# A change to a kernel

A Trainium2 kernel in Tile. Each change is traced through the code before it is run; then its result is given, and at the end why.

## The inputs

From the reference program:

~~~python
D_MODEL = 1024
BATCH = 1
SEQ = 256
DEPTH = 1
PLE_DIM = 256
SGU_CHUNK = 128
SGU_GROUPS = 8
SGU_WIDTH = D_MODEL
SGU_GROUP_DIM = SGU_WIDTH // SGU_GROUPS
ATT_HEADS = 16
HEAD_DIM = 64
ATT_WIDTH = ATT_HEADS * HEAD_DIM
MOBA_BLOCK = 256
MOBA_TOPK = 3
Q_CHUNK = 64
REL_BUCKETS = 32
REL_MAX_DIST = 1024
D_FF = 4 * D_MODEL
EPS = 1e-6
SPLITS = (SGU_WIDTH, SGU_WIDTH, ATT_WIDTH, ATT_WIDTH, ATT_WIDTH, D_MODEL, D_MODEL)
IN_COLS = sum(SPLITS)
_gather_blocks = jax.vmap(jax.vmap(lambda blocks, idx: blocks[idx]))
SSD_HEAD_DIM = 64
D_SSD = D_MODEL
SSD_HEADS = D_SSD // SSD_HEAD_DIM
SSD_GROUPS = 2
SSD_STATE = 128
CONV_K = 4
SSD_CHUNK = 128
CONV_CH = D_SSD + 2 * SSD_GROUPS * SSD_STATE
ATTN_HEAD_DIM = 64
D_ATTN = D_MODEL
ATTN_Q_HEADS = D_ATTN // ATTN_HEAD_DIM
ATTN_KV_HEADS = 2
Q_PER_KV = ATTN_Q_HEADS // ATTN_KV_HEADS
D_KV = ATTN_KV_HEADS * ATTN_HEAD_DIM
WINDOW = 128
ATTN_SCALE = ATTN_HEAD_DIM ** -0.5
D_MIX = D_SSD + D_ATTN
MOE_GROUPS = 8
TOP_K = 2
def setup_inputs(seed=0):
    out = dict(first_inputs(seed))
    for name, value in second_inputs(seed + 1).items():
        if name != "x":
            out[name + "_2"] = value
    return out
def setup_inputs(seed=0):
    import zlib
    import numpy as np
    out = dict(_drawn_inputs(seed))
    spreads = {}
    factors = {'ln_v_g': 3.988,
     'ln_v_b': 6.666,
     'norm_ple_g': 5.083,
     'conv_b_2': 2.727,
     'd_skip_2': 6.491,
     'ssd_norm_2': 3.778,
     'attn_sinks_2': 5.111,
     'attn_norm_2': 2.793,
     'norm_ffn_2': 4.178,
     'norm_final_2': 2.818}
    for name, (base, spread) in spreads.items():
        noise = np.random.default_rng([zlib.crc32(name.encode()), seed]).standard_normal(out[name].shape)
        drawn = base * np.exp(spread * noise) if base else spread * noise
        out[name] = __import__('jax').numpy.asarray(drawn.astype(out[name].dtype))
    for name, factor in factors.items():
        out[name] = (out[name] * factor).astype(out[name].dtype)
    return out
~~~

## The kernel

This version passes the check below. Parts that the changes do not touch are left out, as marked.

~~~python
from contextlib import ExitStack
from itertools import islice
import concourse.bass as bass
import concourse.tile as tile
from concourse import mybir
from concourse._compat import with_exitstack
from concourse.masks import make_identity
F32 = mybir.dt.float32
F32R = mybir.dt.float32r
I32 = mybir.dt.int32
AF = mybir.ActivationFunctionType
OP = mybir.AluOpType
AX = mybir.AxisListType
PSUM = bass.MemoryType.PSUM
DRAM = bass.MemoryType.DRAM
P = 128
S = 256
NT = 2
D = 1024
KD = D // P
EPS = 1e-6
NEG = -1e30
H = 16
HD = 64
BUCKETS = 32
BIASW = 384
@with_exitstack
def mega(ctx, tc, a, out, dbg=None):
    nc = tc.nc
    a = {n: (v[0] if v.shape[0] == 1 and len(v.shape) > 1 else v) for n, v in a.items()}
    dbg = dbg or {}
    def dump(name, t):
        if name in dbg:
            nc.gpsimd.dma_start(dbg[name], t)
    def pool(stack, name, bufs=1, **kw):
        return stack.enter_context(tc.tile_pool(name=name, bufs=bufs, **kw))
    cst = pool(ctx, "cst")
    rawp = pool(ctx, "rawp", bufs=4)
    wp = pool(ctx, "wp", bufs=6)
    act = pool(ctx, "act")
    gp = pool(ctx, "gp", bufs=2)
    tt = pool(ctx, "tt")
    sm = pool(ctx, "sm", bufs=4)
    drp = pool(ctx, "drp", space=DRAM)
    acc = pool(ctx, "acc", bufs=5, space=PSUM)
    mm = pool(ctx, "mm", bufs=3, space=PSUM)
    def fence(ins, on):
        if on is not None:
            tc.add_manual_dep(ins.ins, on.ins.name, mybir.DependencyInfo(
                mybir.DependencyClass.NoSync, mybir.DependencyReason.DATA), reason="the other one goes first")
    last_pow, last_copy, sqs = [None], [None, None], {}
    def row(ap, n, name, p=gp, tag="g", eng=None):
        t = p.tile([P, n], F32, tag=tag, name=name)
        x = (eng or nc.gpsimd).dma_start(t, bass.AP(tensor=ap.tensor, offset=ap.offset, ap=[[0, P], [1, n]]))
        if p is cst or name in ("g_ln", "b_ln"):
            fence(x, last_pow[0])
        return t
    xres = act.tile([P, NT, D], F32, name="xres")
# ... lines 59 to 61 left out
    ident = cst.tile([P, P], F32, name="ident")
    make_identity(nc, ident)
    negh = cst.tile([P, 1], F32, name="negh")
    nc.gpsimd.memset(negh, -0.5)
    ones = cst.tile([P, P], F32, name="ones")
    nc.gpsimd.memset(ones, 1.0)
    tri = cst.tile([P, P], F32, name="tri")
    nc.gpsimd.affine_select(tri, ones, [[1, P]], OP.is_ge, 0.0, base=0, channel_multiplier=-1)
    gtm = cst.tile([P, P], F32, name="gtm")
    nc.gpsimd.affine_select(gtm, ones, [[-1, P]], OP.is_gt, 0.0, base=0, channel_multiplier=1)
    ltm = cst.tile([P, P], F32, name="ltm")
    nc.gpsimd.affine_select(ltm, ones, [[1, P]], OP.is_gt, 0.0, base=0, channel_multiplier=-1)
    ring, after, between, begun = [], [], [], []
    last_load = [None]
    def load(ap, shape, **kw):
        if ring:
            ring.append(ring.pop(0))
            raw = ring[-1][:, :shape[0] * shape[1]].rearrange("p (a b) -> p a b", a=shape[0])
        else:
            raw = rawp.tile([P] + shape, F32, tag="raw", name="raw")
        last_load[0] = nc.sync.dma_start(raw, ap, **kw)
        for _ in range(2 if begun and between else 0):
            nc.sync.dma_start(*between.pop(0))
        return raw
    def split(raw, shape, buf=None):
        hi, lo = buf or [wp.tile([P] + shape, F32R, tag="w" + x, name="w" + x) for x in ("hi", "lo")]
        both = [nc.scalar.copy(hi, raw), nc.vector.tensor_tensor(lo, raw, hi.bitcast(F32), op=OP.subtract)]
        on = after.pop() if after else None
        for x in both:
            fence(x, on)
        return hi, lo
    def mm3(ps, l, r, lsel, rsel, first, last):
        nc.tensor.matmul(ps, l[0][lsel], r[0][rsel], start=first, stop=False)
        nc.tensor.matmul(ps, l[0][lsel], r[1][rsel], start=False, stop=False)
        nc.tensor.matmul(ps, l[1][lsel], r[0][rsel], start=False, stop=last)
    def rms(src, dst, gain, n=D, inplace=False):
        ss = sm.tile([P, 1], F32, tag="ss", name="ss")
        sq = gp.tile([P, D], F32, tag="xn", name="sq") if inplace else dst
        nc.scalar.activation(sq, src, AF.Square, accum_out=ss)
        nc.vector.tensor_scalar(ss, ss, 1.0 / n, EPS, op0=OP.mult, op1=OP.add)
        rs = sm.tile([P, 1], F32, tag="rs", name="rs")
        last_pow[0] = nc.gpsimd.tensor_tensor(rs, ss, negh, op=OP.pow)
        nc.vector.scalar_tensor_tensor(dst, src, rs, gain, op0=OP.mult, op1=OP.mult)
    def split_ps(hi, lo, ps, scale=None):
        if scale is None:
            last_copy[0] = nc.scalar.copy(hi, ps)
            last_copy[1] = nc.vector.tensor_tensor(lo, ps, hi.bitcast(F32), op=OP.subtract)
            return last_copy[1]
        else:
            nc.scalar.mul(hi, ps, scale)
            nc.vector.scalar_tensor_tensor(lo, ps, scale, hi.bitcast(F32), op0=OP.mult, op1=OP.subtract)
    def to_t(src, hl, t, k0=0, n=KD, pp=(mm, "mm"), scale=None):
        for q in range(0, n, 4):
            w = min(4, n - q)
            ps = pp[0].tile([P, 4, P], F32, tag=pp[1], name="tps")
            for i in range(w):
                nc.tensor.transpose(ps[:, i, :], src[:, (q + i) * P:(q + i + 1) * P], ident)
            sl = (slice(None), slice(k0 + q, k0 + q + w), slice(t * P, (t + 1) * P))
            split_ps(hl[0][sl], hl[1][sl], ps[:, :w, :], scale)
    def hl_tile(p, shape, name):
        return (p.tile(shape, F32R, name=name + "hi", tag=name + "hi"),
                p.tile(shape, F32R, name=name + "lo", tag=name + "lo"))
    ts = lambda t: slice(t * P, (t + 1) * P)
    al = slice(None)
    def block_a(*args, **kw):
        for _ in steps_a(*args, **kw):
            pass
    def block_b(*args):
        for _ in steps_b(*args):
            pass
    def steps_a(hT, w, n0s, evac, spare=()):
# ... lines 133 to 140 left out
        for t in range(NT):
            for n, n0 in enumerate(n0s):
                ps = mm.tile([P, 512], F32, tag="mm", name="pa")
# ... lines 144 to 150 left out
    def steps_b(hT, ap, evac):
        raw = load(ap, [KD, 2 * P])
        ps = mm.tile([P, 2, S], F32, tag="mm", name="pb")
        for j in range(2):
            wt = split(raw[:, :, j * P:(j + 1) * P], [KD, P])
            for k in range(KD):
                mm3(ps[:, j, :], wt, hT, (al, k, al), (al, k, al), k == 0, k == KD - 1)
                if j == 1 and k == KD - 1:
                    evac(ps)
                yield 0.33
    def weave(crit, fill):
        with tc.manual_schedule(engines={mybir.EngineType.PE}):
            clock, wait = 0.0, [0.0] * len(crit)
            crit = list(crit)
            fine = lambda x: x() if callable(x) else x <= clock
            while fill or any(crit):
                for i, g in enumerate(crit):
                    if g and fine(wait[i]):
                        with soon():
                            r = next(g, None)
# ... lines 171 to 176 left out
                else:
# ... lines 178 to 182 left out
                    else:
                        clock = min([x for g, x in zip(crit, wait) if g and not callable(x)] or [clock])
    def rows_of(w, order=None):
        v = w.rearrange("(k p) n -> p k n", p=P)
        raw = None
        for kk in order or range(w.shape[0] // P):
            if kk % 2 == 0:
                raw = load(v[:, kk:kk + 2, :], [2, D])
            yield split(raw[:, kk % 2, :], [D])
    def accs(p=None, tag="acc"):
        p = p or acc
        return [[p.tile([P, 512], F32, tag=tag, name="po") for _ in range(2)] for _ in range(NT)]
    def row_mm(ps, l, wt, k, t, first, last, ns=range(2)):
        for n in ns:
            mm3(ps[t][n], l, wt, (al, k, ts(t)), (al, slice(n * 512, n * 512 + 512)), first, last)
# ... lines 198 to 200 left out
        held = []
# ... lines 202 to 215 left out
    def wide(name):
        return tuple(tt.tile([P, KD, S], F32R, tag=name + x, name=name + x) for x in ("hi", "lo"))
    hT = wide("hT")
    def normed(t, gain):
        xn = gp.tile([P, D], F32, tag="xn", name="xn")
        rms(xres[:, t, :], xn, gain)
        return xn
    cols = lambda n: slice(n * 512, (n + 1) * 512)
    def mean_sq(ss, n=D, eps=EPS):
        ms = sm.tile([P, 1], F32, tag="ss", name="ms")
        nc.vector.tensor_scalar(ms, ss[:, 0:1], 1.0 / n, eps, op0=OP.mult, op1=OP.add)
        nc.vector.scalar_tensor_tensor(ms, ss[:, 1:2], 1.0 / n, ms, op0=OP.mult, op1=OP.add)
        return ms
    def inv_root(ms):
        rs = sm.tile([P, 1], F32, tag="rs", name="rs")
        last_pow[0] = nc.gpsimd.tensor_tensor(rs, ms, negh, op=OP.pow)
        return rs
    def scaled(dst, src, rs, gain):
        for n in range(2):
            nc.vector.scalar_tensor_tensor(dst[:, cols(n)], src[:, cols(n)], rs, gain[:, cols(n)], op0=OP.mult, op1=OP.mult)
    def soon_t(xn, t):
        with soon():
            to_t(xn, hT, t, pp=(acc, "acc"))
    def add_res(t, n, ps):
        nc.vector.tensor_tensor(xres[:, t, cols(n)], xres[:, t, cols(n)], ps, op=OP.add)
    ps = acc.tile([P, 4, P], F32, tag="acc", name="warm")
# ... lines 242 to 251 left out
    def now():
        for f in later:
            f()
        later.clear()
# ... lines 256 to 258 left out
    qT = bp.tile([P, H // 2, S], F32, name="qT")
    kT = bp.tile([P, H // 2, S], F32, name="kT")
    vat = tt.tile([P, NT, D], F32, tag="atTlo", name="vat")
    w_in = a["w_in"]
    w_in_v = w_in.rearrange("(k p) n -> p k n", p=P)
    vs = bp.tile([P, NT, D], F32, name="vs")
    us = bp.tile([P, NT, D], F32, name="us")
    def bias():
        rbt = bp.tile([64, H], F32, name="rbt")
        nc.vector.memset(rbt[32:64, :], NEG)
        fence(nc.gpsimd.dma_start(rbt[0:BUCKETS, :], a["rel_bias"]), last_pow[0])
        hot = tp.tile([BUCKETS + 1, BIASW], F32, tag="s", name="hot")
        fence(nc.gpsimd.dma_start(hot, a["hot"]), last_pow[0])
        pbias = acc.tile([P, 512], F32, tag="acc", name="pbias")
        nc.tensor.matmul(pbias[:H, :BIASW], rbt[:BUCKETS + 1, :], hot, start=True, stop=True)
        brow = tp.tile([H, BIASW], F32, tag="pT", name="brow")
        nc.vector.tensor_copy(brow, pbias[:H, :BIASW])
        L, R = BIASW - 1, 16
        bdr = drp.tile([H, R, L], F32, name="bdr")
# ... lines 278 to 281 left out
    def spatial():
        wsg = gp.tile([P, 8, P], F32, tag="xn", name="wsg")
        nc.scalar.dma_start(wsg, a["w_sgu_spatial"].rearrange("g t s -> t g s"))
        for q in range(2):
            ps = acc.tile([P, 4, P], F32, tag="acc", name="wps")
            for i in range(4):
                nc.tensor.transpose(ps[:, i, :], wsg[:, 4 * q + i, :], ident)
            nc.vector.tensor_tensor(wsT[:, 4 * q:4 * q + 4, :], ps, tri[:, None, :].to_broadcast([P, 4, P]), op=OP.mult)
    W = bp.tile([P, H, S], F32, name="W")
    wsT = bp.tile([P, 8, P], F32, name="wsT")
# ... lines 292 to 298 left out
    bsr = tp.tile([8, P], F32, tag="sg", name="bsr")
    fence(nc.gpsimd.dma_start(bsr, a["b_sgu_spatial"]), last_pow[0])
    ps = acc.tile([P, 512], F32, tag="acc", name="bps")
    nc.tensor.transpose(ps[:, :8], bsr, ident[:8, :8])
    bsg = bp.tile([P, 8], F32, name="bsg")
# ... lines 304 to 306 left out
    for t in range(NT):
        st = sm.tile([P, 2, 6], F32, tag="st", name="st")
        for i in range(2):
            nc.vector.bn_stats(st[:, i, :], vs[:, t, i * 512:(i + 1) * 512])
        mv = sm.tile([P, 2], F32, tag="mv", name="mv")
        nc.vector.bn_aggr(mv, st)
        ve = sm.tile([P, 1], F32, tag="ss", name="ve")
        nc.vector.tensor_scalar(ve, mv[:, 1:2], EPS, None, op0=OP.add)
        rs = sm.tile([P, 1], F32, tag="rs", name="rs")
# ... lines 316 to 319 left out
        for q in range(2):
            ps = acc.tile([P, 4, P], F32, tag="acc", name="sps")
# ... lines 322 to 333 left out
    def ahead(gen):
        with soon():
            return next(gen, 0)
    def qk(i):
        for dst, n0 in ((qT, 2048), (kT, 3072)):
            yield from steps_b(hT, w_in_v[:, :, n0 + i * 256:n0 + (i + 1) * 256],
                               lambda ps: nc.vector.tensor_copy(dst[:, 2 * i:2 * i + 2, :], ps))
# ... lines 341 to 343 left out
    yb = tt.tile([P, NT, D], F32, tag="atThi", name="yb")
    lsum = bp.tile([P, NT, H], F32, name="lsum")
# ... lines 346 to 348 left out
    def attention():
        def scores(t, j0):
            kn = P * (t + 1)
            psc = [acc.tile([P, 2, S], F32, tag="acc", name="psc") for _ in range(2)]
# ... lines 353 to 357 left out
            for i in range(2):
                h0 = 2 * j0 + i
                s = tp.tile([P, 2, S], F32, name="s")
# ... lines 361 to 363 left out
                nm = sm.tile([P, 2], F32, tag="nm", name="nm")
# ... lines 365 to 371 left out
        def turn(t, s):
            pt = acc.tile([P, 4, P], F32, tag="acc", name="pt")
            for jj in range(2):
                for kt in range(t + 1):
                    nc.tensor.transpose(pt[:, jj * (t + 1) + kt, :], s[:, jj, ts(kt)], ident)
            pT = tp.tile([P, 4, P], F32, name="pT")
            nc.scalar.copy(pT[:, :2 * (t + 1), :], pt[:, :2 * (t + 1), :])
            return pT
        todo = [(t, half, jq) for half in range(2) for t in range(NT) for jq in range(2)]
        ss = scores(0, 0)
        yield 0.9, 3.5
        for u, (t, half, jq) in enumerate(todo):
            if jq == 0:
                pav = acc.tile([P, 8, HD], F32, tag="acc", name="pav")
# ... lines 386 to 401 left out
            if jq == 1:
                hs = slice(half * 8, half * 8 + 8)
                ri = sm.tile([P, 8], F32, tag="ri", name="ri")
# ... lines 405 to 410 left out
    sgb = bp.tile([P, NT, D], F32, tag="vs", name="sgb")
    def join(t, n):
        sl = cols(n)
        if ("y", t, n) in done and ("b", t, n) in done and ("m", t, n) not in done:
            done.add(("m", t, n))
            nc.vector.scalar_tensor_tensor(yb[:, t, sl], sgb[:, t, sl], 1.0, yb[:, t, sl], op0=OP.add, op1=OP.mult)
        if ("m", t, n) in done and ("a", t, n) in done:
            nc.vector.tensor_tensor(us[:, t, sl], us[:, t, sl], yb[:, t, sl], op=OP.add)
            done.add(("s", t, n))
    def gates():
# ... lines 421 to 424 left out
            def gate_b(n, t, ps):
                nc.scalar.activation(sgb[:, t, cols(i)], ps, AF.Tanh, scale=0.5)
                done.add(("b", t, i))
                with soon():
                    join(t, i)
            yield from steps_a(hT, w_in, [6144 + i * 512], gate_b)
        for i in range(2):
            def gate_a(n, t, ps):
                sg = tp.tile([P, 512], F32, name="sg")
                with soon():
                    nc.scalar.activation(sg, ps, AF.Tanh, scale=0.5)
                    nc.vector.scalar_tensor_tensor(us[:, t, cols(i)], sg, 1.0, us[:, t, cols(i)], op0=OP.add, op1=OP.mult)
                    done.add(("a", t, i))
                    join(t, i)
# ... lines 439 to 443 left out
    def merged():
        for n in range(2):
            for t in range(NT):
                yield 0.0, lambda: ("s", t, n) in done and ("a", t, 1) in done
                yield 0.0, 2.5
                to_t(us[:, t, cols(n)], hT, t, 4 * n, 4, pp=((mm, "mm"), (acc, "acc"))[t], scale=0.5)
                done.add(("t", t, n))
                yield 0.45, 0.5
# ... lines 452 to 458 left out
    prj = fp.tile([P, NT, D], F32, name="prj", bufs=1)
    g_ffn = row(a["norm_ffn_g"], D, "g_ffn")
    def add_norm(gain, first=None):
        cur = {}
        def done(t, n, ps):
            add_res(t, n, ps)
            if n == 0:
                cur[t] = gp.tile([P, D], F32, tag="xn", name="xn"), sm.tile([P, 2], F32, tag="sh", name="sh")
# ... lines 467 to 478 left out
    pin = fp.tile([P, NT, 256], F32, name="pin", bufs=1)
    nc.scalar.dma_start(pin, a["p"][0].rearrange("(t q) d -> q t d", q=P))
    pTs = (fp.tile([P, 2, S], F32R, name="pThi", bufs=1), fp.tile([P, 2, S], F32R, name="pTlo", bufs=1))
# ... lines 482 to 487 left out
    for t in range(NT):
        for n in range(2):
            sl = slice(n * 512, (n + 1) * 512)
            ps = mm.tile([P, 512], F32, tag="mm", name="ppj")
# ... lines 492 to 502 left out
    cbr = cst.tile([12, P], F32, name="cbr")
    fence(nc.gpsimd.dma_start(cbr, a["conv_b_2"].rearrange("(c p) -> c p", p=P)), last_pow[0])
    mW = cst.tile([P, S], F32, name="mW")
# ... lines 506 to 509 left out
    NB = 16
    acts = {}
    ff2_rows = rows_of(a["w_ff2"])
    def ff1(b):
        hl = [fp.tile([P, 2, S], F32R, name="ah" + x, bufs=3) for x in ("hi", "lo")]
        def evac(ps):
            with soon() if b == NB - 1 else ExitStack():
                r = fp.tile([P, 2, S], F32, name="r")
                nc.scalar.activation(r, ps, AF.Relu)
                nc.vector.tensor_tensor(r, r, r, op=OP.mult)
                split_ps(hl[0], hl[1], r)
        block_b(hT, w1v[:, :, b * 256:(b + 1) * 256], evac)
        acts[b] = hl
# ... lines 523 to 528 left out
    held = []
# ... lines 530 to 541 left out
    def rows(t, b, ns):
        for l, wt, k, bb in held:
            if bb == b:
                row_mm(po, l, wt, k, t, False, b == NB - 1 and k == 1, ns=ns)
# ... lines 546 to 562 left out
    def spare(name):
        return [tt.tile([P, 2, 2, 512], F32R, tag="atT" + x, name=name + x) for x in ("hi", "lo")]
    tail, rms_last = {}, {}
    def ple(n, t, ps):
        sl = cols(n)
        sg = fp.tile([P, 512], F32, name="sg2")
        nc.scalar.activation(sg, ps, AF.Tanh, scale=0.5)
        with soon():
# ... lines 571 to 573 left out
            if n == 0:
                tail[t] = (gp.tile([P, D], F32, tag="xn", name="xn"), sm.tile([P, 2], F32, tag="sh", name="sh"),
                           sm.tile([P, 2], F32, tag="sh", name="sy"))
# ... lines 577 to 598 left out
    cwr = rawp.tile([4, 1536], F32, tag="raw", name="cwr")
    nc.gpsimd.dma_start(cwr, a["conv_w_2"])
    cwT = cp.tile([P, 12, 4], F32, name="cwT")
    cbT = cp.tile([P, 12], F32, name="cbT")
    ps = mm.tile([P, 512], F32, tag="mm", name="cps")
# ... lines 604 to 610 left out
    zs = cp.tile([P, NT, D], F32, name="zs")
    def silu2(n, t, ps):
        z = zs[:, t, n * 512:(n + 1) * 512]
        nc.scalar.activation(z, ps, AF.Tanh, scale=0.5)
        nc.vector.scalar_tensor_tensor(z, z, 1.0, ps, op0=OP.add, op1=OP.mult)
# ... lines 616 to 619 left out
    k2T = cp.tile([P, S], F32, name="k2T")
    v2 = cp.tile([P, NT, P], F32, name="v2")
    dtx = cp.tile([P, NT, H], F32, name="dtx")
    raw = load(w2i[:, :, 3600:3728], [KD, P])
    rawv = rawp.tile([P, KD, 144], F32, tag="raw", name="rawv")
# ... lines 625 to 627 left out
    ps = mm.tile([P, 512], F32, tag="mm", name="pk2")
# ... lines 629 to 632 left out
    for t in range(NT):
        ps = mm.tile([P, 512], F32, tag="mm", name="pv2")
# ... lines 635 to 638 left out
    sp = lambda n: cp.tile([P, NT, H], F32, name=n)
# ... lines 640 to 653 left out
    q2T = [cq.tile([P, 4, S], F32, tag="big", name="q2T", bufs=4) for _ in range(2)]
    def q_block(i):
        raw = rawp.tile([P, KD, 2, P], F32, tag="raw", name="raw")
# ... lines 657 to 659 left out
        ps = mm.tile([P, 2, S], F32, tag="mm", name="pq2")
        for j in range(2):
            hi = wp.tile([P, KD, P], F32R, tag="whi", name="whi")
            lo = wp.tile([P, KD, P], F32R, tag="wlo", name="wlo")
# ... lines 664 to 679 left out
    def window_attention():
        per_t = {}
        def scores(t, jq):
            kn = P * (t + 1)
            c0 = P * (1 - t)
            if jq == 0:
                per_t[t] = cq.tile([P, 2, 8], F32, name="nma"), cq.tile([P, 2, 8], F32, name="ls2")
            nma, ls2 = per_t[t]
            psc = [acc.tile([P, 2, S], F32, tag="acc", name="psc2") for _ in range(2)]
# ... lines 689 to 694 left out
            for i in range(2):
                s = cq.tile([P, 2, S], F32, name="s2")
                nc.vector.scalar_tensor_tensor(s[:, :, :kn], psc[i][:, :, :kn], HD ** -0.5,
                                               mW[:, None, c0:c0 + kn].to_broadcast([P, 2, kn]), op0=OP.mult, op1=OP.add)
                mx = sm.tile([P, 2], F32, tag="nm", name="mx")
# ... lines 700 to 708 left out
        def turn(t, s):
            pt = acc.tile([P, 4, P], F32, tag="acc", name="pt2")
            for jj in range(2):
                for kt in range(t + 1):
                    nc.tensor.transpose(pt[:, jj * (t + 1) + kt, :], s[:, jj, ts(kt)], ident)
            pT = cq.tile([P, 4, P], F32, name="pT2")
            nc.scalar.copy(pT[:, :2 * (t + 1), :], pt[:, :2 * (t + 1), :])
            return pT
        todo = [(t, jq) for t in range(NT) for jq in range(4)]
        ss = scores(0, 0)
        yield 0.9, 4.38
        for u, (t, jq) in enumerate(todo):
            if jq == 0:
                pav = [acc.tile([P, 8, HD], F32, tag="acc", name="pav2") for _ in range(2)]
# ... lines 723 to 737 left out
            if jq == 3:
# ... lines 739 to 743 left out
                at = gp.tile([P, D], F32, tag="xn", name="at")
# ... lines 745 to 747 left out
                xn = gp.tile([P, D], F32, tag="xn", name="xn")
# ... lines 749 to 755 left out
    xbT = cp.tile([P, 12, S], F32, name="xbT")
    def xbc(i):
        def conv(ps):
            for j in range(2):
                c = 2 * i + j
                y = cq.tile([P, S], F32, tag="rr", name="cy")
                nc.scalar.activation(y, ps[:, j, :], AF.Identity, bias=cbT[:, c:c + 1], scale=cwT[:, c, 3:4])
                for sft in range(1, 4):
                    nc.vector.scalar_tensor_tensor(y[:, sft:], ps[:, j, :S - sft], cwT[:, c, 3 - sft:4 - sft],
                                                   y[:, sft:], op0=OP.mult, op1=OP.add)
                nc.scalar.activation(xbT[:, c, :], y, AF.Tanh)
                nc.vector.scalar_tensor_tensor(xbT[:, c, :], xbT[:, c, :], 1.0, y, op0=OP.add, op1=OP.mult)
            done.add(("xbc", i))
        yield from steps_b(hT, w2i[:, :, 1024 + i * 256:1024 + (i + 1) * 256], conv)
    g_ssd = row(a["ssd_norm_2"], D, "g_ssd")
    stT = cp.tile([P, 2, 512], F32, name="stT")
    def ssd(c):
        yield 0.0, lambda: ("xbc", 3) in done and (c == 0 or "at" in done)
        yield 0.0, 9.75
        xsA = cq.tile([P, D], F32, tag="big", name="xsA", bufs=4)
        for q in range(2):
            ps = mm.tile([P, 4, P], F32, tag="mm", name="xps")
# ... lines 778 to 780 left out
        xdt = cq.tile([P, D], F32, tag="big", name="xdt", bufs=4)
        nc.vector.tensor_tensor(hv(xdt), hv(xsA), hb(dt_[:, c, :]), op=OP.mult)
        yield 0.9, 0.0
        cbm = cq.tile([P, 2, P], F32, name="cbm", bufs=1)
        ps = mm.tile([P, 512], F32, tag="mm", name="pcb")
# ... lines 786 to 789 left out
        ps = mm.tile([P, 512], F32, tag="mm", name="pac")
        nc.tensor.matmul(ps[:, :H], tri if c else gtm, av[:, c, :], start=True, stop=True)
        edc = cq.tile([P, H], F32, name="edc")
# ... lines 793 to 796 left out
        def segments(g):
            mts = []
            for q in range(2):
                h0 = 8 * g + 4 * q
                rr = cq.tile([P, 4, P], F32, name="rr")
                nc.gpsimd.tensor_tensor(rr, tri[:, None, :].to_broadcast([P, 4, P]), hb(av[:, c, h0:h0 + 4], P),
                                        op=OP.mult)
                mt = cq.tile([P, 4, P], F32, name="mt", bufs=4)
                ps = mm.tile([P, 4, P], F32, tag="mm", name="pseg")
# ... lines 806 to 812 left out
        for g in range(2):
            gs = slice(g * 512, (g + 1) * 512)
            ps = mm.tile([P, 8, HD], F32, tag="mm", name="pyd")
# ... lines 816 to 822 left out
        if c == 0:
            ba = cq.tile([P, 2, P], F32, name="ba", bufs=1)
            ps = mm.tile([P, 4, P], F32, tag="mm", name="pba")
# ... lines 826 to 830 left out
            for g in range(2):
                ps = mm.tile([P, 512], F32, tag="mm", name="pst")
# ... lines 833 to 835 left out
        else:
            yield 0.9, lambda: "st" in done
            for g in range(2):
                gs = slice(g * 512, (g + 1) * 512)
                po2 = mm.tile([P, 8, HD], F32, tag="mm", name="pyo")
                nc.tensor.matmul(po2, xbT[:, 10 + g, ts(c)], stT[:, g, :], start=True, stop=True)
                t2 = cq.tile([P, 8, HD], F32, tag="rr", name="t2")
# ... lines 843 to 847 left out
        ss = sm.tile([P, 2], F32, tag="ss2", name="ss2")
        sq = gp.tile([P, D], F32, tag="xn", name="sq")
# ... lines 850 to 853 left out
        rs = sm.tile([P, 2], F32, tag="rs2", name="rs2")
# ... lines 855 to 861 left out
    def fill2():
        for i in range(1, 4):
            yield from q_block(i)
        for i in (4, 5, 0, 1, 2, 3):
            yield from xbc(i)
        yield from steps_a(hT, w2, [512], lambda n, t, ps: silu2(1, t, ps))
        done.add("z")
        while "at" not in done:
            yield 0
        yield from islice(wo2, 8)
    wo2 = out_proj([hT, atT], a["w_out_2"], lambda *x: router(*x), order=list(range(8, 16)) + list(range(8)))
    weave([window_attention(), ssd(0), ssd(1)], fill2())
    b3.close()
    NG, NE, F, GS = 8, 8, 512, 64
    rawm = pool(ctx, "rawm", bufs=5)
    mp = pool(ctx, "mp")
    mq = pool(ctx, "mq", bufs=2)
    g_f2 = row(a["norm_ffn_2"], D, "g_f2")
    wr = mp.tile([P, KD, NG + NG * NE], F32, name="wr")
    nc.gpsimd.dma_start(wr[:, :, :NG], a["w_router_group_2"].rearrange("(p k) g -> p k g", k=KD))
    nc.gpsimd.dma_start(wr[:, :, NG:], a["w_router_expert_2"].rearrange("(p k) g -> p k g", k=KD))
    lg = mp.tile([P, NT, NG + NG * NE], F32, name="lg")
    tAT = {}
    rsq, last_tT = {}, [None]
    def router(t, n, ps):
        add_res(t, n, ps)
        if n == 0:
            rsq[t] = gp.tile([P, D], F32, tag="xn", name="xn"), sm.tile([P, 2], F32, tag="sh", name="sh")
# ... lines 890 to 893 left out
        if t == 0:
            tAT["A"] = mp.tile([P, NT, KD, P], F32, name="tA")
        tA = tAT["A"]
        tT = [mq.tile([P, 4, P], F32, tag="hid", name="tT") for _ in range(2)]
        by_k = lambda x: x.rearrange("q (p k) -> q k p", k=KD)
        for q in range(2):
            ks = slice(4 * q, 4 * q + 4)
            nc.vector.tensor_tensor(tA[:, t, ks], by_k(xres[:, t, :])[:, ks], by_k(g_f2)[:, ks], op=OP.mult)
            ps = mm.tile([P, 4, P], F32, tag="mm", name="tps")
            for i in range(4):
                nc.tensor.transpose(ps[:, i, :], tA[:, t, 4 * q + i, :], ident)
            last_tT[0] = nc.scalar.copy(tT[q], ps)
        rs = inv_root(mean_sq(ss))
        ps = mm.tile([P, 512], F32, tag="mm", name="plg")
# ... lines 908 to 913 left out
    tA = tAT["A"]
    dump("h1", xres)
    with soon():
        rdx = cst.tile([P, 8], F32, name="rdx")
        nc.gpsimd.iota(rdx, pattern=[[-1, 8]], base=8, channel_multiplier=0, allow_small_or_imprecise_dtypes=True)
        slot = mp.tile([P, P], F32, name="slot")
        nc.gpsimd.iota(slot, pattern=[[1, P]], base=0, channel_multiplier=0, allow_small_or_imprecise_dtypes=True)
        slot2 = mp.tile([P, P], F32, name="slot2")
        nc.gpsimd.iota(slot2, pattern=[[0, 2], [1, GS]], base=0, channel_multiplier=0, allow_small_or_imprecise_dtypes=True)
        r1 = lambda n: mp.tile([P, NT], F32, name=n)
        r8 = lambda n: mp.tile([P, NT, 8], F32, name=n)
        def first_max(x, mx, oh):
            nt = x.shape[1]
            b8 = lambda x: x[:, :, None].to_broadcast([P, nt, 8])
            nc.vector.tensor_reduce(mx, x, AX.X, OP.max)
            nc.vector.tensor_tensor(oh, x, b8(mx), op=OP.is_equal)
            nc.vector.tensor_tensor(oh, oh, rdx[:, None, :].to_broadcast([P, nt, 8]), op=OP.mult)
            m2 = sm.tile([P, nt], F32, tag="fm", name="fm")
            nc.vector.tensor_reduce(m2, oh, AX.X, OP.max)
            nc.vector.tensor_tensor(oh, oh, b8(m2), op=OP.is_equal)
        gm, G, tmp, rank, key0 = r1("gm"), r8("G"), r8("tmp"), r1("rank"), r1("key0")
        ranked = []
        for t in range(NT):
            tt_ = slice(t, t + 1)
            first_max(lg[:, tt_, :8], gm[:, tt_], G[:, tt_])
            ps = mm.tile([P, 512], F32, tag="mm", name="prk")
# ... lines 940 to 950 left out
    sel = mp.tile([P, NT, 8, 8], F32, name="sel")
    which = mp.tile([P, 8], I32, name="which")
    ovx = mp.tile([P, 3], I32, name="ovx")
    over, base = mp.tile([P, 8], F32, name="over"), mp.tile([P, 8], F32, name="base")
    manyx = mp.tile([P, 64], I32, name="manyx")
# ... lines 956 to 980 left out
    def plan():
        ps = mm.tile([P, 512], F32, tag="mm", name="pct")
        for t in range(NT):
            nc.tensor.matmul(ps[:, :8], ones, G[:, t, :], start=t == 0, stop=t == 1)
        c64 = lambda n: mp.tile([P, 8, 8], F32, name=n)
        col = lambda x: x[:, :, None].to_broadcast([P, 8, 8])
        lin = lambda x: x[:, None, :].to_broadcast([P, 8, 8])
        size = mp.tile([P, 8], F32, name="size")
        nc.vector.scalar_tensor_tensor(size, ps[:, :8], 16.0, rdx, op0=OP.mult, op1=OP.add)
        nc.vector.memset(size[:, 0:1], -1.0)
        gidx = mp.tile([P, 8], F32, name="gidx")
# ... lines 992 to 994 left out
        place = mp.tile([P, 8], F32, name="place")
# ... lines 996 to 1002 left out
        at_ = mp.tile([P, 8], F32, name="at_")
# ... lines 1004 to 1011 left out
    def beyond():
        b1 = lambda n, w=1: mp.tile([P, w], F32, name=n)
        r, at, ovi, off, mem = b1("bey_r", 8), b1("bey_at", 8), b1("ovi", 3), b1("bey_off"), r8("bey_mem")
# ... lines 1015 to 1044 left out
    def count():
        for t in range(NT):
            nc.vector.tensor_tensor(sel[:, t], keys_[:, t, :, None].to_broadcast([P, 8, 8]),
                                    osel[:, t, None, :].to_broadcast([P, 8, 8]), op=OP.mult)
        ps = mm.tile([P, 512], F32, tag="mm", name="pct")
        for t in range(NT):
            nc.tensor.matmul(ps[:, :64], ones, sel[:, t].rearrange("p g e -> p (g e)"), start=t == 0, stop=t == 1)
        nc.vector.tensor_copy(manyx, ps[:, :64])
    ev = lambda w: w.rearrange("e (p k) n -> p e k n", p=P)
    wg, wu, wd = ev(a["w_gate_2"]), ev(a["w_up_2"]), ev(a["w_down_2"])
    xgb = tuple(tt.tile([P, 2, KD, P], F32R, tag="hT" + x, name="xg" + x) for x in ("hi", "lo"))
    pairs = mp.tile([P, GS], F32, name="pairs")
    nc.vector.tensor_tensor(pairs, ident[:, :GS], ident[:, GS:], op=OP.add)
    def halves(hl, src):
        nc.scalar.copy(hl[:, :, 0], src)
        return nc.vector.tensor_tensor(hl[:, :, 1], src, hl[:, :, 0].bitcast(F32), op=OP.subtract)
    def two(x):
        return x.rearrange("p k (a b) -> p k a b", a=2)
    def prepare(keys, b, small, xgs, gws, v):
        oh = mq.tile([P, NT, P], F32, name="oh", bufs=1)
# ... lines 1065 to 1070 left out
        pss = [acc.tile([P, kn, w], F32, tag="acc", name="pgx") for _ in range(KD // kn)]
# ... lines 1072 to 1083 left out
        pgw = mm.tile([P, 512], F32, tag="mm", name="pgw")
        for t in range(NT):
            nc.tensor.matmul(pgw[:, :8], oh[:, t, :], wsel[:, t, :], start=t == 0, stop=t == 1)
        ps = acc.tile([P, 4, P], F32, tag="acc", name="poh")
# ... lines 1088 to 1090 left out
        gw = mq.tile([P, 8], F32, name="gw")
        nc.vector.tensor_copy(gw, pgw[:, :8])
        ohT = mq.tile([P, NT, P], F32R, name="ohT")
        nc.scalar.copy(ohT, ps[:, :NT, :])
        gws[v] = gw, ohT
        yield
    def value(ap, hi):
        ins, (n,) = nc.values_load_multi_w_load_instructions(
            ap, engines=(mybir.EngineType.SP,), min_val=0, max_val=hi, skip_runtime_bounds_check_because="a count or an index")
        for x in ins:
            fence(x, last_load[0])
        return n
    conds = {}
    def wanted(i):
        if i is None:
            return {}
        if i not in conds:
            conds[i] = {"cond": value(manyx[0:1, i:i + 1], S) > 0}
        return conds[i]
    def pass3(ps, x, w, k, wsel, first, last):
        mm3(ps, x, w, (al, k, al), wsel, first, last)
    def pass2(ps, x, w, k, wsel, first, last):
        nc.tensor.matmul(ps, x[0][:, k, :], w[0][wsel], start=first, stop=False)
        nc.tensor.matmul(ps, x[0][:, k, :], w[1][wsel], start=False, stop=last)
    def turned(hids, i, pp, gw, small, plain, hl=None):
        hl = hl or hl_tile(mp, [P, 4, P], "hidT")
        if small:
            ps = mm.tile([P, 2, 4, GS], F32, tag="mm", name="pht")
            for j, x in enumerate(pp):
                for q in range(4):
                    nc.tensor.matmul(ps[:, j, q, :], x[:, ts(q)], pairs, start=True, stop=True)
            yield AHEAD
            h = mp.tile([P, 4, GS], F32, tag="wr", name="hs")
# ... lines 1124 to 1126 left out
            yield
            n = 3 if plain else 4
            nc.scalar.copy(two(hl[0])[:, :n, 0], h[:, :n])
            yield
            nc.vector.tensor_tensor(two(hl[0])[:, :n, 1], h[:, :n], two(hl[0])[:, :n, 0].bitcast(F32), op=OP.subtract)
            hids[i] = h, hl
        else:
            ps = mm.tile([P, 4, P], F32, tag="mm", name="pht")
            for q in range(4):
                nc.tensor.transpose(ps[:, q, :], pp[0][:, ts(q)], ident)
            yield AHEAD
            last_copy[0] = nc.scalar.copy(hl[0], ps)
            yield
            nc.vector.tensor_tensor(hl[1], ps, hl[0].bitcast(F32), op=OP.subtract)
            hids[i] = None, hl
        yield
    ssf = mp.tile([P, NT, 2], F32, name="ssf")
    def squares(t, n, ps):
        nc.scalar.activation(ps, xres[:, t, cols(n)], AF.Square, accum_out=ssf[:, t, n:n + 1])
    def summed(pd, ohT, done=lambda *x: None):
        yg = (gp.tile([P, D], F32R, tag="xn", name="yghi"), gp.tile([P, D], F32R, tag="xn", name="yglo"))
        wait = []
        yield AHEAD - 1
        for n in range(2):
            split_ps(yg[0][:, cols(n)], yg[1][:, cols(n)], pd[n])
            yield
        for n in range(2):
            for t in range(NT):
                ps = acc.tile([P, 512], F32, tag="acc", name="psct")
                for i in range(2):
                    nc.tensor.matmul(ps, ohT[:, t, :], yg[i][:, cols(n)], start=i == 0, stop=i == 1)
                yield 2
                if wait:
                    wait.pop()()
                wait.append(lambda t=t, n=n, ps=ps: (add_res(t, n, ps), done(t, n, ps)))
        yield 2
        wait.pop()()
    AHEAD = 3
    def moe(keys, expert, visits, small=lambda g: False, skip=False, begin=(), on_the_way=iter(())):
        todo = [(v, g, e, es) for v, (g, es) in enumerate(visits) for e in es]
        n = len(todo)
        plain = lambda i: skip and small(todo[i][1]) and i < n - 2
        index = lambda i: todo[i][1] * NE + todo[i][2] if skip and i >= 3 else None
        order = []
        for i in range(n + 1):
            for kind in "gu" if i < n else "":
                order += [(i, kind, c) for c in range(4)]
            if i:
                order += [(i - 1, "d", c) for c in ((0, 1, 3, 2) if plain(i - 1) else range(4))]
        xgs, gws, where, raws, wts, sums, hids, pds, gus = {}, {}, {}, {}, {}, {}, {}, {}, {}
        steps = []
        def fetch(s):
            i, kind, c = order[s]
            v, g, e, es = todo[i]
            if i not in where:
                where[i] = expert(g, e)
            kw, r = wanted(index(i)), raws.get((i, kind, c // 2))
            if kind == "d":
                if i == n - 1:
                    r = load(wd[:, where[i], c:c + 1, :], [1, D], **kw)
                elif r is None:
                    r = raws[i, kind, c // 2] = load(wd[:, where[i], c // 2 * 2:c // 2 * 2 + 2, :], [2, D], **kw)
                if i < n - 1:
                    r = r[:, c % 2:c % 2 + 1, :]
                wts[s] = r if c == 3 and plain(i) else split(r, [1, D])
            else:
                if r is None:
                    r = raws[i, kind, c // 2] = load((wg if kind == "g" else wu)[:, where[i], c // 2 * 4:c // 2 * 4 + 4, :], [4, F], **kw)
                wts[s] = split(r[:, c % 2 * 2:c % 2 * 2 + 2, :], [2, F])
        def multiply(s):
            i, kind, c = order[s]
            v, g, e, es = todo[i]
            sm_, wt = small(g), wts.pop(s)
            mult = pass2 if sm_ else pass3
            if kind == "d":
                if e == es[0] and c == 0:
                    pds[v] = [acc.tile([P, 512], F32, tag="acc", name="pd") for _ in range(2)]
                if i not in hids:
                    finish(steps)
                h, hl = hids[i]
                for m in range(2):
                    if c == 3 and plain(i):
                        nc.tensor.matmul(pds[v][m][:GS, :], h[:, 3, :], wt[:, 0, cols(m)], start=False, stop=False)
                    else:
                        mult(pds[v][m], hl, wt, c, (al, 0, cols(m)), e == es[0] and c == 0,
                             e == es[-1] and c == (2 if plain(i) else 3))
                return
            if c == 0:
                sums[i, kind] = mm.tile([P, 512], F32, tag="mm", name="pgu")
            for k in range(2):
                mult(sums[i, kind], xgs[v], wt, 2 * c + k, (al, k, al), c + k == 0, c + k == 4)
        def copied(i, kind):
            v, g, e, es = todo[i]
            yield AHEAD - 1
            gw = gws[v][0][:, e:e + 1]
            ps = sums.pop((i, kind))
            if small(g):
                x = mq.tile([P, F], F32, tag="hid", name="gu")
                nc.scalar.copy(x, ps) if kind == "g" else nc.scalar.mul(x, ps, gw)
                gus.setdefault(i, []).append(x)
            elif kind == "g":
                x = mq.tile([P, F], F32, tag="hid", name="hid")
# ... lines 1229 to 1233 left out
        def follow(s):
            i, kind, c = order[s]
            v, g, e, es = todo[i]
            last = s + 1 == len(order) or order[s + 1][:2] != (i, kind)
            if kind in "gu":
                if last:
                    steps.append([1, copied(i, kind)])
                if kind == "u" and last and e == es[max(0, len(es) - 4)] and v + 1 < len(visits):
                    g2 = visits[v + 1][0]
                    steps.append([1, prepare(keys(g2), (v + 1) % 2, small(g2), xgs, gws, v + 1)])
                if i == 0 and kind == "u" and last:
                    finish(steps)
                    steps.append([1, turned(hids, 0, gus.pop(0), gws[v][0], small(g), plain(0))])
                return
            if i + 1 < n and (last if i + 2 < n else c == 1):
                g1 = todo[i + 1][1]
                hl = None
                if i + 2 == n:
                    finish(steps)
                    hl = [x[:, (todo[i + 1][0] + 1) % 2, :4] for x in xgb]
                x = turned(hids, i + 1, gus.pop(i + 1), None, small(g1), plain(i + 1), hl)
                steps.append([next(x), x])
            if last and e == es[-1] and i < n - 1:
                steps.append([1, summed(pds.pop(v), gws[v][1])])
        def finish(gens):
            for _, x in gens:
                for _ in x:
                    pass
            gens.clear()
        with soon():
            prep = prepare(keys(visits[0][0]), 0, small(visits[0][0]), xgs, gws, 0)
            while 0 not in xgs:
                next(prep)
            for f in begin[:2]:
                f()
        after[:] = [last_tT[0]] * 4 + [None] * 2 if skip else []
        ahead = 0
        with ExitStack() as fixed:
            for s in range(len(order)):
                while ahead < len(order) and ahead <= s + AHEAD:
                    fetch(ahead)
                    ahead += 1
                if s == 4:
                    after.clear()
                multiply(s)
                if s == 0:
                    with soon():
                        finish([[0, prep]])
                        for f in begin[2:]:
                            f()
                if skip and s == 8:
                    fixed.enter_context(tc.manual_schedule(engines={
                        mybir.EngineType.PE, mybir.EngineType.Activation, mybir.EngineType.DVE}))
                if s > 120:
                    next(on_the_way, None)
                for x in list(steps):
                    x[0] -= 1
                    if x[0] == 0:
                        r = next(x[1], steps)
                        if r is steps:
                            steps.remove(x)
                        else:
                            x[0] = r or 1
                follow(s)
            finish(steps)
        with soon():
            finish([[0, summed(pds.pop(len(visits) - 1), gws[len(visits) - 1][1], squares)]])
    for i in range(9):
        p = rawm if i % 2 or i > 6 else rawp
        ring.append(p.tile([P, 4 * F], F32, tag="raw", name="ring"))
    for x in ("hi", "lo"):
        ring.append(tt.tile([P, 4 * F], F32, tag="atT" + x, name="ring"))
    bases = {}
    def in_order(g, e):
        if g == 0:
            return e
        if g not in bases:
            bases[g] = value(which[0:1, g:g + 1], NG - 1)
        return bass.ds(bases[g] * NE + e, 1)
    every = list(range(NE))
    moe(lambda g: [(keys[:, t, g:g + 1] if g else key0[:, t:t + 1]) for t in range(NT)], in_order,
        [(0, every[:3])] + [(g, every[3 * (g == 0):]) for g in (1, 2, 3, 7, 4, 5, 6, 0)],
        small=lambda g: g < NG - 1, skip=True, begin=(plan, weights, count), on_the_way=beyond())
    flag = nc.values_load(ovx[0:1, 0:1], min_val=0, max_val=1, skip_runtime_bounds_check_because="it is 0 or 1")
    again = [nc.values_load(ovx[0:1, x:x + 1], engines=(mybir.EngineType.SP,), min_val=0, max_val=NG - 1,
                            skip_runtime_bounds_check_because="a group's index") for x in (1, 2)]
    with tc.If(flag > 0):
        moe(lambda x: [keyx[x][:, t:t + 1] for t in range(NT)], lambda x, e: bass.ds(again[x] * NE + e, 1),
# ... lines 1322 to 1324 left out
    for t in range(NT):
        xn = gp.tile([P, D], F32, tag="xn", name="xn")
# ... lines 1327 to 1330 left out
_INS = ['x', 'p', 'norm_mix_g', 'w_in', 'w_sgu_spatial', 'b_sgu_spatial', 'ln_v_g', 'ln_v_b', 'rel_bias', 'w_out',
# ... lines 1332 to 1335 left out
_EDGES = list(range(17)) + [21, 27, 35, 46, 59, 77, 99, 128, 166, 216]
def _bias_onehot():
    import numpy as np
    hot = np.zeros((BUCKETS + 1, BIASW), np.float32)
    for m in range(BIASW):
        dist = S - 1 - m
        b = BUCKETS if dist < 0 else max(i for i, e in enumerate(_EDGES) if e <= dist)
        hot[b, m] = 1.0
    return hot
def kernel(**inputs):
# ... lines 1346 to 1352 left out
    for name in _INS + ["hot"]:
# ... lines 1354 to 1358 left out
        args[name] = nc.dram_tensor(f"in_{name}_dram", arr.shape, _mybir.dt.from_np(arr.dtype), kind="ExternalInput").ap()
    o = nc.dram_tensor("out_0_dram", (1, S, D), F32, kind="ExternalOutput").ap()
# ... lines 1361 to 1365 left out
~~~

## The check

Each version is built for the chip and then run in the instruction-level simulator with its race detector on. The run must end, and the outputs must be finite and agree with the reference within bounds. A version can fail by a data race, a semaphore race, a deadlock, NaN or inf, wrong values, a read of memory that it has not written, or a refusal by the build. The simulator fills memory that was never written with NaN and refuses most reads of bytes that still belong to an earlier tile. Tile gives a tile its slot at its first write; tiles of one tag take their slots in the order in which the code first writes them, while other ready work may be reordered; a deadlock over slots is found when the kernel is built.

## Change 1, to the kernel above

~~~diff
--- before.py
+++ after.py
@@ -35,8 +35,9 @@
     def pool(stack, name, bufs=1, **kw):
         return stack.enter_context(tc.tile_pool(name=name, bufs=bufs, **kw))
     cst = pool(ctx, "cst")
-    rawp = pool(ctx, "rawp", bufs=4)
-    wp = pool(ctx, "wp", bufs=6)
+    wst = ExitStack()
+    rawp = pool(wst, "rawp", bufs=4, side="right")
+    wp = pool(wst, "wp", bufs=6, side="right")
     act = pool(ctx, "act")
     gp = pool(ctx, "gp", bufs=2)
     tt = pool(ctx, "tt")
@@ -911,6 +912,9 @@
         nc.vector.tensor_scalar(tA[:, t], tA[:, t], rs, None, op0=OP.mult)
     for _ in wo2:
         pass
+    wst.close()
+    rawr = pool(ctx, "rawr", bufs=4, side="right", reuse_waits="tile")
+    wq = pool(ctx, "wq", bufs=3, side="right", reuse_waits="tile")
     tA = tAT["A"]
     dump("h1", xres)
     with soon():
@@ -1165,7 +1169,7 @@
     def moe(keys, expert, visits, small=lambda g: False, skip=False, begin=(), on_the_way=iter(())):
         todo = [(v, g, e, es) for v, (g, es) in enumerate(visits) for e in es]
         n = len(todo)
-        plain = lambda i: skip and small(todo[i][1]) and i < n - 2
+        plain = lambda i: skip and small(todo[i][1]) and i % 2 and i < n - 2
         index = lambda i: todo[i][1] * NE + todo[i][2] if skip and i >= 3 else None
         order = []
         for i in range(n + 1):
@@ -1180,19 +1184,29 @@
             v, g, e, es = todo[i]
             if i not in where:
                 where[i] = expert(g, e)
-            kw, r = wanted(index(i)), raws.get((i, kind, c // 2))
-            if kind == "d":
-                if i == n - 1:
-                    r = load(wd[:, where[i], c:c + 1, :], [1, D], **kw)
-                elif r is None:
-                    r = raws[i, kind, c // 2] = load(wd[:, where[i], c // 2 * 2:c // 2 * 2 + 2, :], [2, D], **kw)
-                if i < n - 1:
-                    r = r[:, c % 2:c % 2 + 1, :]
-                wts[s] = r if c == 3 and plain(i) else split(r, [1, D])
+            if s in wts:
+                return
+            kw = wanted(index(i))
+            def both(r, q, n):
+                m = sum(x.shape[1] for x in r) // q
+                hl = [wq.tile([P, 2, q, n], F32R, tag="w" + x, name="w" + x) for x in ("hi", "lo")]
+                for k, x in enumerate(r):
+                    w = m // len(r)
+                    split(x.rearrange("p (m q) n -> p m q n", m=w), None, [y[:, k * w:k * w + w] for y in hl])
+                for k in range(m):
+                    wts[s + k] = [x[:, k] for x in hl]
+            if kind != "d":
+                r = load((wg if kind == "g" else wu)[:, where[i], 2 * c:2 * c + 4, :], [4, F], **kw)
+                both([r], 2, F)
+            elif i == n - 1:
+                both([load(wd[:, where[i], x:x + 1, :], [1, D], **kw) for x in (c, c + 1)], 1, D)
+            elif c == 3:
+                r = load(wd[:, where[i], 2:4, :], [2, D], **kw)
+                wts[s], raws[i] = r[:, 1:2, :], r
+            elif c == 2 and plain(i):
+                both([raws.pop(i)[:, :1, :]], 1, D)
             else:
-                if r is None:
-                    r = raws[i, kind, c // 2] = load((wg if kind == "g" else wu)[:, where[i], c // 2 * 4:c // 2 * 4 + 4, :], [4, F], **kw)
-                wts[s] = split(r[:, c % 2 * 2:c % 2 * 2 + 2, :], [2, F])
+                both([load(wd[:, where[i], c:c + 2, :], [2, D], **kw)], 1, D)
         def multiply(s):
             i, kind, c = order[s]
             v, g, e, es = todo[i]
@@ -1266,7 +1280,7 @@
                 next(prep)
             for f in begin[:2]:
                 f()
-        after[:] = [last_tT[0]] * 4 + [None] * 2 if skip else []
+        after[:] = [last_tT[0]] * 2 + [None] if skip else []
         ahead = 0
         with ExitStack() as fixed:
             for s in range(len(order)):
@@ -1299,7 +1313,7 @@
         with soon():
             finish([[0, summed(pds.pop(len(visits) - 1), gws[len(visits) - 1][1], squares)]])
     for i in range(9):
-        p = rawm if i % 2 or i > 6 else rawp
+        p = rawm if i % 2 or i > 6 else rawr
         ring.append(p.tile([P, 4 * F], F32, tag="raw", name="ring"))
     for x in ("hi", "lo"):
         ring.append(tt.tile([P, 4 * F], F32, tag="atT" + x, name="ring"))
~~~

### Trace

1. The diff, hunk by hunk.
   - `rawp` (tag raw, 4 slots) and `wp` (tags whi, wlo, 6 slots each) move to an ExitStack `wst` with `side="right"`.
   - After `for _ in wo2: pass`, `wst.close()` runs, and `rawr` (4) and `wq` (3) open on the right with `reuse_waits="tile"`.
   - `plain` gains `i % 2`, so only odd experts keep it.
   - `fetch` loads and splits chunks in pairs, through `both`, into `wq` tiles `[P, 2, q, n]`.
   - `after` becomes two fences and one None.
   - Ring entries 0, 2, 4, 6 come from `rawr`.

2. Space. The old pools hold 4 slots of 2048 fp32 (4 x 8192 = 32768 bytes) plus 12 slots of 1024 values (12 x 4096 = 49152 bytes). The new ones hold 4 x 8192 = 32768 bytes plus 2 tags x 3 slots x 2048 x 4 = 49152 bytes. The sums are equal at 81920 bytes, and the old pools close before the new ones open. Growth is zero.

3. Does anything still use a closed pool? Printed `rawp.tile` calls are `cwr`, `rawv`, `q_block` and the fallback in `load`; `wp.tile` appears in `q_block` and in the default of `split`. All but the helpers are traced before `wst.close()`. `wo2`, the generator that calls the helpers through `rows_of`, is exhausted on the line above it. After that, `load` takes the `if ring:` branch, since eleven entries are appended before the first `moe`, and every printed `split` call passes a two-item list. `[P] + shape` with `shape=None` sits in the untaken arm of `buf or`. Parts of `weights`, `beyond` and `between` are left out; nothing printed reaches the old names.

4. Is the recycled right-hand memory ordered? The new tiles lie over old `raw`, `whi`, `wlo` bytes. Their last readers are the `wo2` splits and matmuls, all traced earlier, and Tile makes a release for each tile from its accessors. `reuse_waits="tile"` asks by its name for waits per tile; how the builder carries it out is not shown. No printed instruction of `wo2` waits on a write to `rawr` or `wq`, so those waits point backward in trace order and form no cycle.

5. Run `fetch` for i=0. `order` starts g0..g3, u0..u3. At s=0, c=0, the load takes rows `2 * c:2 * c + 4` = 0:4 as `[P, 4, 512]`. In `both`, m = 4 // 2 = 2, the tile is `[P, 2, 2, 512]`, w = 2, and `wts[0]`, `wts[1]` receive `[P, 2, 512]`. Step 1 returns at `if s in wts`. At c=2 rows 4:8 go to steps 2 and 3. `multiply` reads `(al, k, al)` with k 0 or 1 and x chunk `2 * c + k`: for c=1 these are chunks 2 and 3, which match rows 2 and 3.

6. Down weights, even i (not plain): c=0 loads rows 0:2, q=1, m=2, giving `[P, 1, 1024]` to c=0 and c=1. c=2 misses `c == 3` and the plain arm, so it loads 2:4 and also fills c=3. The `c == 3` arm is therefore never entered for it. Row content is right.

7. Odd plain i: the order is 0, 1, 3, 2. c=0 fills the next step, c=1. Then c=3 loads rows 2:4, stores `r[:, 1:2, :]` (row 3) and keeps `raws[i]`. c=2 pops it and splits `[:, :1, :]`, row 2: m = 1, and only half 0 of the `wq` tile is written. Only `x[:, 0]` is handed out, so the unwritten half is never read.

8. Last expert, i = n-1: `plain` is false; c=0 loads two single rows, m = 2, w = 1, and splits them into halves 0 and 1. c=2 loads 2 and 3. Shapes `[P, 1, 1, D]` agree on both sides. The shorter loads fill only `[:, :1024]` of a ring tile and only that is read.

9. Three `wq` slots against `AHEAD = 3`. Before `multiply(s)`, fetches reach s+3. At s=0: pairs 0, 2. At s=1: fetch 4 gives pairs 0, 2, 4, three slots. At s=3: fetch 6 needs a fourth tile and takes the slot of pair 0, whose readers s=0 and s=1 were already issued. For a plain block at s0: at s0+1 live tiles are pair s0, the c=2 tile, and pair s0+4, again three. At s0+3, fetch s0+6 joins c=2 and pair s0+4, and pair s0 was consumed at s0 and s0+1. Could the fixed PE/ACT/DVE order from s=8 deadlock? Each split waits only on work emitted before it, so the order has no backward need.

10. Ring life. There are still six loads per ordinary expert: two g, two u, two d. For a plain block the raw c=3 row is read by the PE at position s0+2, and `raws.pop(i)` comes on the very next fetch, with no load between. Eleven slots follow before reuse. These are persistent tiles, so Tile orders the next DMA after the ACT, DVE and PE readers. Experts 0 to 2 have `index` None and make 18 unconditional full-width loads, filling all eleven entries before any conditional load can be skipped. A skipped load leaves finite old weights, not unwritten bytes.

11. Does the narrower `plain` leave `hl` part 3 unwritten? `turned` gets `plain(i + 1)` and `multiply` and `fetch` use the same `plain(i)`. Even i copies n = 4 parts into `hl` and `pass2` reads k = 3 from it; odd i copies three and uses `h[:, 3, :]`. The value 0 from `i % 2` is falsy everywhere it is used. The stop flag falls on c=3 when not plain and c=2 when plain, each the last issued. The start flag stays with c=0, so, as the Trainium skill's PSUM page describes, the has_written bits are cleared once per group and later matmuls add; the plain c=3 matmul on `[:GS]` adds in columns already set.

12. `after` pops from its end: None for steps 0-1, then two fences for steps 2-3 and 4-5. The old list covered the same steps (two free, four fenced). Step 4 is fetched at s=1, before `after.clear()` at s == 4.

13. Operand legality. `hi` and `lo` are SBUF F32R tiles, written by ACT and DVE with contiguous `[P, 2, 2, 512]` patterns and source views of equal shape. Both fp32 DVE inputs are SBUF tiles starting at partition 0, so the quadrant warning on the Trainium skill's VectorE page is not triggered. Matmul outputs stay 512 fp32 columns, one bank.

14. Weighing: the sequence of pairs, slot counts, space and flags all close. The riskiest new access is the first writes of `rawr` and `wq` over bytes of `rawp` and `wp`; the exhausting `for _ in wo2` loop before `wst.close()`, with Tile's release per tile, closes it. Builder handling of `side` and `reuse_waits` is the remaining unknown. The version is expected to pass.

Verdict before the run: it passes the check (chance of passing: 80 in 100).

### Result

The version passed the check. It also gave the right result on a Trainium2 chip.

## Why change 1 passed

A near version deadlocked:

~~~text
DeadlockException: Deadlock detected!
Tile whi_13305 (needed by I-13307, InstTensorCopy from kernel.py::89) is waiting for a slot of tag 'whi' (without tag= or offset=, a tile's tag is its name) of pool 'wq' (bufs=3); all of that tag's slots are held by whi_13267, whi_13287, whi_13296.
If the tiles on a line above must be live at the same time, raise bufs= for their tag or give some of them another tag.
  line 1372, in kernel: with _tile.TileContext(nc, schedule_with_timeline_sim=True) as tc:
~~~

From that version to this one:

~~~diff
--- before.py
+++ after.py
@@ -1188,21 +1188,24 @@
                 return
             kw = wanted(index(i))
-            def both(r, m, q, n):
+            def both(r, q, n):
+                m = sum(x.shape[1] for x in r) // q
                 hl = [wq.tile([P, 2, q, n], F32R, tag="w" + x, name="w" + x) for x in ("hi", "lo")]
-                split(r.rearrange("p (m q) n -> p m q n", m=m), None, [x[:, :m] for x in hl])
+                for k, x in enumerate(r):
+                    w = m // len(r)
+                    split(x.rearrange("p (m q) n -> p m q n", m=w), None, [y[:, k * w:k * w + w] for y in hl])
                 for k in range(m):
                     wts[s + k] = [x[:, k] for x in hl]
             if kind != "d":
                 r = load((wg if kind == "g" else wu)[:, where[i], 2 * c:2 * c + 4, :], [4, F], **kw)
-                both(r, 2, 2, F)
+                both([r], 2, F)
             elif i == n - 1:
-                both(load(wd[:, where[i], c:c + 1, :], [1, D], **kw), 1, 1, D)
+                both([load(wd[:, where[i], x:x + 1, :], [1, D], **kw) for x in (c, c + 1)], 1, D)
             elif c == 3:
                 r = load(wd[:, where[i], 2:4, :], [2, D], **kw)
                 wts[s], raws[i] = r[:, 1:2, :], r
             elif c == 2 and plain(i):
-                both(raws.pop(i)[:, :1, :], 1, 1, D)
+                both([raws.pop(i)[:, :1, :]], 1, D)
             else:
-                both(load(wd[:, where[i], c:c + 2, :], [2, D], **kw), 2, 1, D)
+                both([load(wd[:, where[i], c:c + 2, :], [2, D], **kw)], 1, D)
         def multiply(s):
             i, kind, c = order[s]
~~~

The easiest place to break is the count of `wq` tiles: three slots per tag, while `ahead <= s + AHEAD` with `AHEAD = 3` fetches four order steps (s to s+3) before `multiply(s)` is traced. That fits three slots only because one tile serves two steps. With pairs, the window s to s+3 touches at most three tiles.

The near version broke this for the last expert: `load(wd[:, where[i], c:c + 1, :], [1, D], **kw), 1, 1, D` took a whole tile for each single chunk. Let s0 be its first down step. Before `multiply(s0)` the live tiles are the singles c=0, 1, 2, 3: four tiles for three slots. The matmul that frees the oldest comes after the waiting split in the traced order and needs `hids` of the last expert, whose Activation copies `finish(steps)` traces behind that split; PE, Activation and DVE are under `manual_schedule` there, so those copies cannot pass it. The message shows this shape: a `whi` of pool `wq` (bufs=3) waits on three holders. Which chunk whi_13305 is, is likely c=3 of the last expert; the message does not name it.

The fixed line is `both([load(wd[:, where[i], x:x + 1, :], [1, D], **kw) for x in (c, c + 1)], 1, D)`: two loads, one tile. The rule comes from the message and the code's counts. Plain experts hold three too, since their c=3 takes no `wq` tile.

The trace in hindsight. Step 9 decided it: three live tiles at s=1, at s=3, and in a plain block at s0+1 and s0+3, all recounted as right. Step 8 supplies the pairing for the last expert, the very lines the near version lacked, though the trace did not tie them to the slot count.

Step 10 is false in "Eleven slots follow before reuse": of eleven ring entries, ten others follow, and the eleventh load after an entry's own reuses that entry. Its conclusion stands.

Step 11 is too broad in "odd i copies three": that holds only for the plain ones. The odd experts of group 7, which is not small, and the last expert are not plain and fill all four parts of `hl`. Its conclusion stands, since `turned`, `fetch` and `multiply` use the same `plain`.

Step 4 rested on a guess from the name `reuse_waits="tile"`, and step 3 in part on left-out lines (`weights`, `beyond`, `between`). The pass settles in the simulator that the reused bytes raised no race or stale read on this build; the chip gave the right result as well.

To carry over. When tiles are widened so that one holds two steps and the slot count is cut, count live tiles per tag over the whole fetch-ahead window, and do it separately for each special branch, the last expert's single chunks above all.
